# A change to a kernel

A Trainium2 kernel in raw Bass. Each change is traced through the code before it is run; then its result is given, and at the end why.

## The inputs

From the reference program:

~~~python
D_MODEL = 1024
BATCH = 1
SEQ = 512
DEPTH = 1
D_MIX = D_MODEL
ATTN_WIDTH = D_MIX // 2
HEAD_DIM = 64
N_HEADS = ATTN_WIDTH // HEAD_DIM
CONV_WIDTH = D_MIX - ATTN_WIDTH
CONV_GROUPS = CONV_WIDTH // HEAD_DIM
CONV_K = 31
D_IN = 3 * ATTN_WIDTH + N_HEADS + 2 * CONV_WIDTH
D_FF = int(math.ceil((8 * D_MODEL / 3) / 256) * 256)
Q_BLOCK = 128
N_MOD = 6
EPS = 1e-6
DEPTH_2 = 2
N_A_LAYERS = DEPTH_2 // 2
N_B_LAYERS = DEPTH_2 - N_A_LAYERS
M_EXPAND = 2
M_D_INNER = M_EXPAND * D_MODEL
M_HEADDIM = 64
M_HEADS = M_D_INNER // M_HEADDIM
M_GROUPS = 4
M_D_STATE = 128
M_D_CONV = 4
M_CHUNK = 128
M_CONV_DIM = M_D_INNER + 2 * M_GROUPS * M_D_STATE
M_IN_DIM = 2 * M_D_INNER + 2 * M_GROUPS * M_D_STATE + M_HEADS
SB_HEAD_DIM = 64
SB_HEADS = D_MODEL // SB_HEAD_DIM
SB_WIDTH = SB_HEADS * SB_HEAD_DIM
SB_BLOCK = 128
_drawn_inputs = setup_inputs
def setup_inputs(seed=0):
    out = dict(first_inputs(seed))
    for name, value in second_inputs(seed + 1).items():
        if name != "x":
            out[name + "_2"] = value
    return out
def setup_inputs(seed=0):
    import zlib
    import numpy as np
    out = dict(_drawn_inputs(seed))
    spreads = {}
    factors = {'conv_b': 8.0,
     'conv_ln_g': 3.706,
     'conv_ln_b': 8.0,
     'mix_pre_g': 2.847,
     'mix_post_g': 3.576,
     'ffn_pre_g': 2.721,
     'ffn_post_g': 4.053,
     'ada_b': 3.491,
     'ada_b_2': 4.789,
     'norm_g_2': 2.669,
     'm_conv_b_2': 8.0,
     'm_d_2': 11.914,
     'm_norm_g_2': 4.145,
     'kv_ada_b_2': 8.0,
     'kv_norm_g_2': 8.0}
    for name, (base, spread) in spreads.items():
        noise = np.random.default_rng([zlib.crc32(name.encode()), seed]).standard_normal(out[name].shape)
        drawn = base * np.exp(spread * noise) if base else spread * noise
        out[name] = __import__('jax').numpy.asarray(drawn.astype(out[name].dtype))
    for name, factor in factors.items():
        out[name] = (out[name] * factor).astype(out[name].dtype)
    return out
~~~

## The kernel

This version passes the check below. Parts that the changes do not touch are left out, as marked.

~~~python
from contextlib import ExitStack
import numpy as np
import concourse.bass as bass
from concourse import mybir
F32 = mybir.dt.float32
F32R = mybir.dt.float32r
ALU = mybir.AluOpType
ACT = mybir.ActivationFunctionType
AX = mybir.AxisListType
P = 128
S = 512
TB = S // P
D = 1024
KT = D // P
# ... lines 15 to 34 left out
FIRST = {}
# ... lines 36 to 39 left out
COUNT = dict(SEGS)
# ... lines 41 to 45 left out
ADA_FIRST = 10
# ... lines 47 to 56 left out
CST = dict(ident=0, upper=1, neg_after=2, neg_from=3, ones=4)
# ... lines 58 to 70 left out
def build(nc, x_in, panels, ada, vecs, cst, w_f, w_dt, x_kept, ac_rows, out):
    ctx = ExitStack()
    with ctx:
        def sem(name):
            return ctx.enter_context(nc.semaphore(name))
        def sbuf(scope, name, shape, dt=F32):
            return scope.enter_context(nc.sbuf_tensor(name, shape, dt))
# ... lines 78 to 94 left out
        eps = sbuf(ctx, "eps", [P, 1])
        exact = sbuf(ctx, "exact", [P, 4, P], F32R)
        ps = ctx.enter_context(nc.psum_tensor("ps", [P, 8, S], F32))
        MODB = 4
        ident = consts[:, CST["ident"], :]
        ones = consts[:, CST["ones"], :]
# ... lines 101 to 117 left out
        acc_ready = sem("acc_ready")
        mod_done = sem("mod_done")
# ... lines 120 to 125 left out
        mod_read = sem("mod_read")
# ... lines 127 to 131 left out
        def load_ada(e, c, i):
            if c >= ADA_OWN + 2:
                e.wait_ge(acc_ready, at(c - 1, i))
# ... lines 135 to 141 left out
        def split_lo(e, c, i):
            e.wait_ge(hi_split, at(c + 1, i))
            e.tensor_tensor(wlo[:, c % 2, :, :], raw[:, c % 2, :, :], whi[:, c % 2, :, :].bitcast(F32),
                            ALU.subtract).then_inc(lo_split, 1)
        def ada_reduce(e, c, i, sums=None):
# ... lines 147 to 151 left out
            for width, before, done in ((4, ada_mul, ada_add), (2, ada_add, ada_add2), (1, ada_add2, acc_ready)):
                e.wait_ge(before, at(c + 1 - ADA_POOL, i))
                if width == 1 and sums is None:
                    e.wait_ge(mod_done, at(c - 1, i))
# ... lines 156 to 158 left out
        def ada_columns(e, c, i):
            e.wait_ge(acc_ready, at(c + 1, i))
# ... lines 161 to 164 left out
            mm.then_inc(mod_done, 1)
        def ada_direct(e, c):
# ... lines 167 to 172 left out
            mm.then_inc(mod_done, 1)
            e.sem_inc(acc_ready, 1)
        def read_mod(e, a0, a1, bank=MODB):
            e.wait_ge(mod_done, a1)
            lo, hi = 2 * a0, 2 * a1
            e.tensor_tensor(mod[:, lo:hi], ps[:, bank, lo:hi], v("ada_b")[:, lo:hi], ALU.add).then_inc(mod_read, 1)
        PASSES = ((whi, 0), (whi, 1), (wlo, 0))
        def in_panel(e, c, qc, i, src, by_token):
            e.wait_ge(lo_split, at(c + 1, i))
            e.wait_ge(pair_free[qc % 2], qc // 2 + 1 + i)
            for b in range(TB if by_token else 2):
                for k in range(KT):
                    for n, (w, part) in enumerate(PASSES):
                        flags = dict(start=(k == 0 and n == 0), stop=(k == KT - 1 and n == 2))
# ... lines 187 to 194 left out
        def stream(e, name, *, load=False, hi=False, lo=False, keep_last=0):
            c0, n = FIRST[name], COUNT[name]
            def step(i, u):
                if load:
                    load_panel(e, c0 + u + 4, i)
                if hi:
                    split_hi(e, c0 + u + 2, i)
                if lo:
                    split_lo(e, c0 + u + 2, i)
            ahead = 4 if load else 2
            whole = min(n, NPAN - ahead - c0)
            if whole == n:
                pairs(e, n - keep_last, step)
            else:
                for k in range(whole):
                    step(k // 2, k % 2)
        nsem = {k: sem(k) for k in ("bank_done", "kept", "sq_ready", "ss_used", "std_ready", "rs_ready", "spread", "scaled",
                                    "x_new0", "x_new1", "h0_ready", "hi_ready", "lo_ready", "coef_ready", "out_ready",
# ... lines 213 to 219 stand in the diff
            for name, n in used.items():
                done[name] += n
            return lambda name, count: (nsem[name], base[name] + count)
# ... lines 223 to 245 stand in the diff
            def bank_written(e, j):
                if j < KT - 1:
                    e.wait_ge(*no("bank_done", j + 1))
                else:
                    e.wait_ge(panels_used, last + 1)
            def on_pe(pe, part):
                for j, b in enumerate(ORDER):
# ... lines 253 to 275 stand in the diff
                    if j >= 3:
                        act.wait_ge(*no("ss_used", j - 2))
                    act.activation(sq[:, j % 3, :], ps[:, k, :], ACT.Square).then_inc(N["sq_ready"], 1)
                token_std(act, no, 0, ORDER[0])
                split_hi(act, last + 2, 0)
                for j, k in enumerate(ORDER):
                    act.wait_ge(*no(f"x_new{j % 2}", j // 2 + 1))
                    if j >= 1:
# ... lines 284 to 293 stand in the diff
                dve.wait_ge(*no("kept", KT))
                dve.wait_ge(*no("spread", 1))
                for j, k in enumerate(ORDER):
                    dve.tensor_tensor(y[:, k, :], y[:, k, :], ps[:, ORDER[0], :], ALU.mult).then_inc(N["scaled"], 1)
# ... lines 298 to 307 stand in the diff
            def on_pool(pool):
                for j in range(0, KT, 2):
# ... lines 310 to 316 stand in the diff
            def coefs(dve):
                dve.scalar_tensor_tensor(out=coef[:, slot, :], in0=m(sc), scalar=1.0, in1=gain, op0=ALU.add,
                                         op1=ALU.mult).then_inc(N["coef_ready"], 1)
            def on_dve(dve, k0=0, k1=KT):
                if k0 == 0:
                    dve.wait_ge(*no("coef_ready", 1))
                def lo(k):
                    dve.wait_ge(*no("hi_ready", k + 1))
                    dve.scalar_tensor_tensor(out=tlo[:, k, :], in0=h0[:, k % 2, :], scalar=m(sh)[:, k:k + 1],
                                             in1=thi[:, k, :].bitcast(F32), op0=ALU.add,
                                             op1=ALU.subtract).then_inc(N["lo_ready"], 1)
                for k in range(k0, k1):
                    if k >= 2:
                        dve.wait_ge(*no("lo_ready", k - 1))
                    dve.scalar_tensor_tensor(out=h0[:, k % 2, :], in0=x[:, k, :], scalar=coef[:, slot, k:k + 1], in1=rs,
                                             op0=ALU.mult, op1=ALU.mult).then_inc(N["h0_ready"], 1)
                    if k > k0:
                        lo(k - 1)
                lo(k1 - 1)
            def on_act(act, k0=0, k1=KT):
                for k in range(k0, k1):
                    act.wait_ge(*no("h0_ready", k + 1))
                    act.activation(thi[:, k, :], h0[:, k % 2, :], ACT.Identity,
                                   bias=m(sh)[:, k:k + 1]).then_inc(N["hi_ready"], 1)
            def on_pe(pe, c, qc):
                pe.wait_ge(pair_free[qc % 2], qc // 2 + 1)
                pe.wait_ge(lo_split, c + 1)
                for k in range(KT):
                    pe.wait_ge(*no("lo_ready", k + 1))
                    for b in range(2):
                        for n, (w, part) in enumerate(PASSES):
                            mm = pe.matmul(ps[:, 2 * (qc % 2) + b, :], w[:, c % 2, 2 * k + b, :],
                                           (thi, tlo)[part][:, k, :], start=(k == 0 and n == 0),
                                           stop=(k == KT - 1 and n == 2), skip_group_check=True)
                mm.then_inc(panels_used, 1)
            def all_low(e):
                e.wait_ge(*no("lo_ready", KT))
            return dict(coefs=coefs, dve=on_dve, act=on_act, pe=on_pe, all_low=all_low)
        read_counts = {(0, ADA_FIRST): 1, (10, 12): 2, (12, 20): 3, (20, 41): 4, (41, 54): 5, (54, 56): 6}
# ... lines 356 to 402 left out
        with ExitStack() as seg:
            first = sbuf(seg, "first", [P, ADA_OWN, KT, 256])
            xsq = sbuf(seg, "xsq", [P, 3, S])
# ... lines 406 to 419 left out
            with nc.Block() as block:
# ... lines 421 to 438 left out
                def _(act):
# ... lines 440 to 444 left out
                    for k in range(KT):
                        if k >= 3:
                            act.wait_ge(xss, k - 2)
                        act.activation(xsq[:, k % 3, :], x[:, k, :], ACT.Square).then_inc(xsq_ready, 1)
                    act.wait_ge(xss, KT)
                    act.wait_ge(pair_free[0], 1)
                    act.activation(rs0[:], ps[:, 0, :], ACT.Sqrt, bias=eps[:, 0:1], scale=1.0 / D).then_inc(x_std, 1)
# ... lines 452 to 463 left out
                def _(dve):
                    dve.memset(eps[:], EPS).then_inc(pair_free[0], 1)
                    dve.memset(coef[:], 0.0).then_inc(pair_free[1], 1)
                    dve.sem_inc(acc_ready, ADA_OWN)
# ... lines 468 to 470 left out
                    for c in range(ADA_FIRST):
                        if c == 3:
                            dve.wait_ge(x_std, 1)
                            dve.reciprocal(rs0[:], rs0[:]).then_inc(x_rs, 1)
                        src = landing(c)
                        counted = first_acc if c < ADA_OWN else acc_ready
                        if c % 2 in slot_user:
                            dve.wait_ge(mod_done, slot_user[c % 2] + 1)
# ... lines 479 to 502 left out
                def _(pe):
                    pe.wait_ge(ada_chain, 1)
                    pe.wait_ge(setup, 32)
                    for c in range(ADA_OWN):
# ... lines 507 to 515 left out
                        mm.then_inc(mod_done, 1)
# ... lines 517 to 519 left out
            with nc.Block() as block:
# ... lines 521 to 527 left out
                def _(dve):
                    read_mod(dve, 0, ADA_FIRST)
                    dve.wait_ge(mod_read, read_counts[(0, ADA_FIRST)])
                    head["coefs"](dve)
                    head["dve"](dve)
        with ExitStack() as kept:
            macc = sbuf(kept, "macc", [P, 8, 256])
            with ExitStack() as seg:
# ... lines 536 to 564 left out
                a0, w0 = ADA_FIRST, FIRST["wo"]
# ... lines 566 to 594 left out
                post1 = post_norm("mix_post", "g1", y1, room[:, 0:3, :], w0 + 3, late=(12, 20, lambda a: macc[:, a - 12, :]))
                pre1 = pre_norm(v("ffn_pre"), "sc2", "sh2", hhi, hlo, room[:, 3:5, :], ps[:, ORDER[1], :])
                with nc.Block() as block:
                    @block.sync
                    def _(sp):
# ... lines 600 to 602 left out
                        for kind, j in ((one[0], int(one[1:])) for one in order):
                            if kind == "a":
                                if j < 14:
                                    sp.wait_ge(mod_done, j - 1)
# ... lines 607 to 612 left out
                    def _(pool):
                        pool.tensor_tensor(sel[:], ident[:, 0:H1], ident[:, 32:32 + H1], ALU.add).then_inc(A["sel"], 1)
# ... lines 615 to 623 left out
                    def _(pe):
# ... lines 625 to 714 left out
                        def mean():
                            pe.wait_ge(A["tap"], len(TAPS))
                            pe.wait_ge(mod_read, read_counts[(10, 12)])
# ... lines 718 to 720 left out
                        def variance():
                            pe.wait_ge(A["centred"], CT)
                            for j in range(CT):
                                pe.wait_ge(A["sq"], j + 1)
# ... lines 725 to 727 left out
                        for n in range(NU + 3):
# ... lines 729 to 736 left out
                            if n in (13, 14):
                                if n == 13:
                                    pe.wait_ge(lo_split, w0 + 1)
# ... lines 740 to 769 left out
                        for r in range(1, 3):
                            pe.wait_ge(lo_split, w0 + r + 1)
# ... lines 772 to 777 left out
                        pe.wait_ge(lo_split, w0 + 4)
# ... lines 779 to 782 left out
                    def _(act):
                        for s in range(DENSE):
                            pair = s % 2
                            bank = ps[:, 2 * pair:2 * pair + 2, :]
# ... lines 787 to 789 left out
                            elif s == 4:
                                act.activation(qhi[:, 0:2, :], bank, ACT.Copy, scale=scale).then_inc(A["qkhi"], 1)
                            elif s == 5:
                                act.activation(khi[:, 0:2, :], bank, ACT.Copy).then_inc(A["qkhi"], 1)
# ... lines 794 to 832 left out
                        for n in range(NU + 4):
                            if n >= 7 and n % 4 == 3:
                                out_hi((n - 7) // 4)
                            if n < NU:
# ... lines 837 to 840 left out
                                for e in range(2):
                                    ins = act.activation(pm[:, n % 3, e, 0:nk], ps[:, 2 + e, 0:nk], ACT.Exp,
                                                         bias=nmx[:, 2 * n + e:2 * n + e + 1],
# ... lines 844 to 847 left out
                            if n in (16, 17):
                                for j in (2 * n - 32, 2 * n - 31):
                                    act.wait_ge(A["centred"], j + 1)
                                    act.activation(lsq[:, j, :], cv[:, j, :], ACT.Square).then_inc(A["sq"], 1)
# ... lines 852 to 856 left out
                        act.activation(lrs[:], ps[:, 4, :], ACT.Sqrt, bias=eps[:, 0:1], scale=1.0 / AW).then_inc(A["std"], 1)
                        split_hi(act, w0 + 2, 0)
                        act.wait_ge(panels_used, 10)
                        for j in range(CT):
                            act.wait_ge(A["scaled"], j + 1)
                            act.activation(lsq[:, j, :], cv[:, j, :], ACT.Silu, bias=v("ln_b", j)).then_inc(A["silu"], 1)
# ... lines 863 to 870 left out
                    def _(dve):
# ... lines 872 to 876 left out
                        for s in range(DENSE):
                            pair = s % 2
                            bank = ps[:, 2 * pair:2 * pair + 2, :]
# ... lines 880 to 898 left out
                            if s == 4:
# ... lines 900 to 909 left out
                                dve.tensor_tensor_scan(ncum, ones[0:H1, 0:1].to_broadcast([H1, S]), nlf, 0.0,
# ... lines 911 to 918 left out
                        def take_half(H):
# ... lines 920 to 929 left out
                            if b == 1:
                                split_lo(dve, c + 2, 0)
# ... lines 932 to 935 left out
                        for n in range(NU + 4):
# ... lines 937 to 942 left out
                            if 1 <= n <= NU:
                                dve.wait_ge(A["exp"], n)
                                dve.reciprocal(rinv[:, 2 * n - 2:2 * n], rsum[:, 2 * n - 2:2 * n]).then_inc(A["rinv"], 1)
                            if n in HALF_AT:
# ... lines 947 to 952 stand in the diff
                            if n == NU:
                                dve.wait_ge(A["mean"], 1)
                                for j in range(CT):
# ... lines 956 to 960 left out
                        dve.reciprocal(lrs[:], lrs[:]).then_inc(A["rstd"], 1)
# ... lines 962 to 964 left out
                                                     op0=ALU.mult, op1=ALU.mult).then_inc(A["scaled"], 1)
                        split_lo(dve, w0 + 2, 0)
                        for j in range(CT):
# ... lines 968 to 975 stand in the diff
                        dve.wait_ge(mod_read, read_counts[(12, 20)])
                        pre1["coefs"](dve)
                        pre1["dve"](dve)
        with ExitStack() as kept:
            macc2 = sbuf(kept, "macc2", [P, 9, 256])
            fg = sbuf(kept, "fg", [P, 2, S])
            def sums(a):
                if a < 50:
                    return macc2[:, a - 41, :]
                return fg[:, (a - 50) // 2, (a % 2) * 256:(a % 2) * 256 + 256]
            with ExitStack() as seg:
# ... lines 987 to 992 left out
                c0, q0, a0 = FIRST["ffn_in"], 10, 20
                parts = [(0, ADA_C2 - a0), (ADA_C2 - a0, FT - 1)]
                with nc.Block() as block:
                    @block.sync
                    def _(sp):
                        pairs(sp, FT - 1, lambda i, r: (load_panel(sp, c0 + r + 4, i), load_ada(sp, a0 + r + 2, i)))
                        load_panel(sp, c0 + 5, (FT - 2) // 2)
                    @block.gpsimd
                    def _(pool):
                        for lo, hi in parts:
                            pairs(pool, hi - lo, lambda i, r, lo=lo: ada_reduce(pool, a0 + lo + r, i))
# ... lines 1004 to 1012 left out
                    def _(dve):
                        def step(i, r):
# ... lines 1015 to 1025 left out
                            split_lo(dve, c0 + r + 2, i)
                        pairs(dve, FT, step)
                        read_mod(dve, 20, 41)
                    @block.tensor
                    def _(pe):
                        pairs(pe, FT - 1, lambda i, r: (in_panel(pe, c0 + 1 + r, q0 + 1 + r, i, (hhi, hlo), False),
                                                        ada_columns(pe, a0 + r, i)))
                c0 = FIRST["ffn_out"]
                last = c0 + COUNT["ffn_out"] - 1
                post2 = post_norm("ffn_post", "g2", y_place[:, 0:KT, :], y_place[:, 8:11, :], last, late=(41, 54, sums))
                pre2 = pre_norm(v("norm2", 0, KT), "msc", "msh", hhi, hlo, y_place[:, 11:13, :],
                                ps[:, ORDER[1], :])
                with nc.Block() as block:
# ... lines 1039 to 1049 left out
                    def _(pool):
                        for a in range(41, 54):
                            ada_reduce(pool, a, 0, sums(a))
                        post2["pool"](pool)
                    @block.scalar
                    def _(act):
                        act.activation(warm[:], ones[:, 0:1], ACT.Sqrt)
                        stream(act, "ffn_out", hi=True, keep_last=1)
                        post2["act"](act)
# ... lines 1059 to 1065 stand in the diff
                    @block.tensor
                    def _(pe):
                        def panel(c, i, k):
                            pe.wait_ge(lo_split, at(c + 1, i))
# ... lines 1070 to 1073 left out
                        def product(c, i, kt, b, k2):
                            for j, (w, part) in enumerate(PASSES):
                                src = (fhi, flo)[part]
                                mm = pe.matmul(ps[:, b, :], w[:, c % 2, k2 * 8 + b, :],
                                               src[:, kt, :] if isinstance(i, int) else src[:, bass.ds(kt + i * 4, 1), :],
                                               start=kt == 0 and j == 0, stop=kt == FT - 1 and j == 2,
                                               skip_group_check=True)
# ... lines 1081 to 1085 left out
                        panel(last - 1, 0, FT - 4)
                        pe.wait_ge(lo_split, last + 1)
                        post2["pe"](pe, lambda b: [product(last, 0, FT - 2 + k2, b, k2) for k2 in range(2)][1])
                        pre2["pe"](pe, FIRST["xbc"], 32)
        with ExitStack() as seg:
# ... lines 1091 to 1100 left out
            G = {k: sem("g_" + k) for k in ("z", "gated", "sq", "ss", "std", "rs", "scaled", "hi", "lo")}
            c0, q0 = FIRST["xbc"], 32
            with ExitStack() as tmp:
# ... lines 1104 to 1112 left out
                with nc.Block() as block:
# ... lines 1114 to 1123 left out
                    def _(act):
                        act.activation(aneg[:, 0:1], v("a_log"), ACT.Exp).then_inc(dt_seq, 1)
                        def step(i, r):
                            pair = (q0 + r) % 2
                            act.wait_ge(panels_used, at(c0 + r + 1, i))
                            for b in range(2):
# ... lines 1130 to 1132 left out
                                act.activation(xbc[:, bass.ds(t, 1), :], ps[:, 2 * pair + b, :], ACT.Identity,
                                               bias=vec[:, bass.ds(bc, 1)],
# ... lines 1135 to 1212 left out
            def norm_part(dve, g):
                dve.wait_ge(G["std"], g + 1)
                dve.reciprocal(state[:, g, :], state[:, g, :]).then_inc(G["rs"], 1)
# ... lines 1216 to 1220 left out
            def lo_part(dve, g):
                for t in range(4 * g, 4 * g + 4):
                    hi, lo = hi_lo(t)
                    dve.wait_ge(G["hi"], t + 1)
                    dve.tensor_tensor(lo, xbc[:, t, :], hi.bitcast(F32), ALU.subtract).then_inc(G["lo"], 1)
# ... lines 1226 to 1229 left out
            with ExitStack() as tmp:
# ... lines 1231 to 1248 left out
                xsq = seg_t[:].rearrange("p a h t -> p a (h t)")
# ... lines 1250 to 1253 left out
                with nc.Block() as block:
                    @block.sync
                    def _(sp):
                        sp.wait_ge(rows_stored, 16 * TB)
                        sp.wait_ge(x_stored, 16)
                        for n in range(NN):
# ... lines 1260 to 1264 left out
                            sp.dma_start(bc[:, n % 2, :, :],
                                         ac_rows[b * HB:(b + 1) * HB, c * P:(c + 1) * P].unsqueeze(0)
                                         .to_broadcast([P, HB, P])).then_inc(M[f"bc{n % 2}"], 16)
# ... lines 1268 to 1273 left out
                    def _(pe):
# ... lines 1275 to 1291 left out
                        def squares(g):
                            if g >= 2:
                                pe.wait_ge(G["std"], g - 1)
                            for t in range(4 * g, 4 * g + 4):
                                pe.wait_ge(G["sq"], t + 1)
# ... lines 1297 to 1363 left out
                        def m_panel(k):
# ... lines 1365 to 1370 left out
                            for j in range(4):
                                parts = hi_lo(4 * g + j)
                                if half == 0:
                                    pe.wait_ge(G["lo"], 4 * g + j + 1)
# ... lines 1375 to 1377 left out
                        def m_part(k, j, f):
                            half, g = divmod(k, MG)
                            for n, (wt, part) in enumerate(PASSES):
                                mm = pe.matmul(ps[:, 4 * half + f, :], wt[:, (cm + k) % 2, 4 * j + f, :],
                                               hi_lo(4 * g + j)[part], start=(g == 0 and j == 0 and n == 0),
                                               stop=(g == MG - 1 and j == 3 and n == 2), skip_group_check=True)
# ... lines 1384 to 1386 left out
                        for k in range(2 * MG - 1):
                            m_panel(k)
                            for t in {4: (0, 1), 5: (2, 3)}.get(k, ()):
                                token_sums(pe, no, 0, t, xsq, 0)
                        k = 2 * MG - 1
                        pe.wait_ge(lo_split, cm + k + 1)
                        for f in range(4):
# ... lines 1394 to 1403 stand in the diff
                        act.wait_ge(M["cols_c"], 3)
                        act.wait_ge(M["wend0"], 1)
                        act.activation(dend[:], dend[:], ACT.Exp).then_inc(M["ends"], 1)
# ... lines 1407 to 1420 left out
                        def group_squares(g):
                            for t in range(4 * g, 4 * g + 4):
# ... lines 1423 to 1425 left out
                                act.activation(gsq[:, t % 4, :], xbc[:, t, :], ACT.Square).then_inc(G["sq"], 1)
                        def x_square(act, t):
# ... lines 1428 to 1430 left out
                            act.activation(xsq[:, t % 2, :], x[:, t, :], ACT.Square).then_inc(nsem["sq_ready"], 1)
                        def group_std(g):
                            act.wait_ge(G["ss"], 4 * g + 4)
                            act.activation(state[:, g, :], ps[:, 4 + g % 2, :], ACT.Sqrt, bias=eps[:, 0:1],
# ... lines 1435 to 1497 left out
                    def _(dve):
# ... lines 1499 to 1504 left out
                        def difference(n):
# ... lines 1506 to 1515 left out
                            if c:
                                dve.wait_ge(M["grow"], n + 1 - NB)
                                dve.tensor_tensor(ce[:, n % 2, :, :], ce[:, n % 2, :, :],
                                                  xbc[:, MT + MG + b // 2, c * P:(c + 1) * P].unsqueeze(1)
                                                  .to_broadcast([P, HB, P]), ALU.mult).then_inc(M["ce"], 1)
# ... lines 1521 to 1585 left out
                        def x_step(t):
# ... lines 1587 to 1592 left out
                            dve.scalar_tensor_tensor(out=x[:, t, :], in0=ps[:, t, :], scalar=m("mg")[:, t:t + 1],
                                                     in1=x[:, t, :], op0=ALU.mult,
                                                     op1=ALU.add).then_inc(nsem["x_new1"], 1)
# ... lines 1596 to 1603 left out
        with ExitStack() as seg:
# ... lines 1605 to 1624 left out
            pre4 = pre_norm(v("norm2", KT, KT), "ssc", "ssh", h2hi, h2lo, h0, ps[:, 7, :], slot=2)
            fin = counting(bank_done=KT - 1, x_new1=KT, sq_ready=KT, ss_used=KT, std_ready=1, rs_ready=1, spread=1,
                           out_ready=KT, out_stored=16 * KT)
            fsq = v2[:].rearrange("p a (b s) -> p (a b) s", b=2)
# ... lines 1629 to 1640 left out
            with nc.Block() as block:
                @block.sync
                def _(sp):
# ... lines 1644 to 1657 left out
                    sp.dma_start(x[:], x_kept).then_inc(x_back, 16)
                    for k in range(KT):
                        sp.wait_ge(*fin("out_ready", k + 1))
                        sp.dma_start(out[ORDER[k]], y[:, ORDER[k], :]).then_inc(nsem["out_stored"], 16)
# ... lines 1662 to 1667 stand in the diff
                        nk = (n % TB + 1) * P
                        pool.wait_ge(B["rest"], n + 1)
                        pool.tensor_tensor(sig[:, n % 3, :, 0:nk], sig[:, n % 3, :, 0:nk],
                                           rest[:, n % 2, :, S - nk + 1:S + 1], ALU.mult).then_inc(B["am"], 1)
                @block.tensor
                def _(pe):
                    pre3["pe"](pe, c0, q0)
                    for j in range(1, 9):
# ... lines 1676 to 1682 stand in the diff
                        t, qb = divmod(n, TB)
                        nk = (qb + 1) * P
                        nw = max(nk, 2 * P)
# ... lines 1686 to 1692 left out
                        for u, (q, k) in enumerate(((qhi, khi), (qhi, klo), (qlo, khi))):
                            for e in range(2):
                                r0 = HD * e
                                pe.matmul(ps[:, 2 + e, 0:nw], q[r0:r0 + HD, t % QS, qb * P:nk],
                                          k[r0:r0 + HD, t, 0:nw], start=u == 0, stop=False, skip_group_check=True)
                        for e in range(2):
                            mm = pe.matmul(ps[:, 2 + e, qb * P:nk], ident_r, exact[:, CST["neg_from"], :],
                                           start=False, stop=True, skip_group_check=True)
                        mm.then_inc(B["z_done"], 1)
                    def turn(n):
# ... lines 1703 to 1705 left out
                        for e in range(2):
                            for kb in range(n % TB + 1):
                                mm = pe.transpose(ps[:, 5 + e, kb * P:(kb + 1) * P],
                                                  sig[:, n % 3, e, kb * P:(kb + 1) * P], ident)
                        mm.then_inc(B["t_done"], 1)
                    def values(n):
                        t, qb = divmod(n, TB)
                        pe.wait_ge(B["amt"], n + 1)
                        if n == TB:
                            pe.wait_ge(mod_read, read_counts[(54, 56)])
# ... lines 1716 to 1745 left out
                    def out_part(r, b, k2i):
                        for u, (w, part) in enumerate(PASSES):
                            mm = pe.matmul(ps[:, b, :], w[:, (sb0 + r) % 2, k2i * 8 + b, :],
# ... lines 1749 to 1751 left out
                                           skip_group_check=True)
# ... lines 1753 to 1805 left out
                    pe.wait_ge(lo_split, sb0 + 4)
                    pe.wait_ge(B["olo"], 8)
                    for j, b in enumerate(ORDER):
# ... lines 1809 to 1817 stand in the diff
                def _(act):
                    pre3["act"](act)
                    for j in range(9):
                        pair = (q0 + j) % 2
                        act.wait_ge(panels_used, c0 + j + 1)
                        bank = ps[:, 2 * pair:2 * pair + 2, :]
                        if 4 <= j < 8:
                            r = j - 4
                            act.activation(v2[:, :, r * 256:(r + 1) * 256],
                                           bank.rearrange("p a (b c) -> p (a b) c", b=2),
                                           ACT.Copy).then_inc(pair_free[pair], 1)
                        elif j < 4:
                            act.activation(khi[:, 2 * j:2 * j + 2, :], bank, ACT.Copy).then_inc(B["khi"], 1)
                        else:
                            act.activation(qhi[:, 0:2, :], bank, ACT.Copy, scale=scale).then_inc(B["qhi"], 1)
                        split_hi(act, c0 + j + 2, 0)
                        if j < 2:
                            pre4["act"](act, 4 * j, 4 * j + 4)
                    act.wait_ge(acc_ready, NADA)
# ... lines 1837 to 1876 left out
                    act.activation(warm[:], ones[:, 0:1], ACT.Sqrt)
# ... lines 1878 to 1880 left out
                    for j, k in enumerate(ORDER):
                        act.wait_ge(*fin("x_new1", j + 1))
                        act.activation(fsq[:, j, :], x[:, k, :], ACT.Square).then_inc(nsem["sq_ready"], 1)
                    token_std(act, fin, 0, ORDER[0])
                @block.vector
                def _(dve):
                    pre3["coefs"](dve)
                    pre4["coefs"](dve)
                    pre3["dve"](dve)
                    split_lo(dve, c0 + 1, 0)
                    dve.memset(zero[:], 0.0).then_inc(B["zero"], 1)
                    dve.memset(rest[:, :, :, S:S + 1], 1.0).then_inc(B["zero"], 1)
                    for j in range(9):
                        pair = (q0 + j) % 2
                        bank = ps[:, 2 * pair:2 * pair + 2, :]
                        if j < 4:
                            dve.wait_ge(B["khi"], j + 1)
                            dve.tensor_tensor(klo[:, 2 * j:2 * j + 2, :], bank,
                                              khi[:, 2 * j:2 * j + 2, :].bitcast(F32),
                                              ALU.subtract).then_inc(pair_free[pair], 1)
                        elif j == 8:
                            dve.wait_ge(B["qhi"], 1)
                            dve.scalar_tensor_tensor(out=qlo[:, 0:2, :], in0=bank, scalar=scale,
                                                     in1=qhi[:, 0:2, :].bitcast(F32), op0=ALU.mult,
                                                     op1=ALU.subtract).then_inc(pair_free[pair], 1)
# ... lines 1906 to 1912 stand in the diff
                        name, i, b, c = half_of(mh)
                        if name == "z":
                            slot = (2 * i + b) % 4
# ... lines 1916 to 1924 left out
                        if b == 1:
                            split_lo(dve, c + 2, 0)
                    def gate(t):
# ... lines 1928 to 1937 left out
                    for n in range(NU + 6):
                        if n < NU:
                            nk = (n % TB + 1) * P
                            dve.wait_ge(B["keep"], n + 1)
                            for e in range(2):
                                turned = rest[:, n % 2, e, S - nk:S][:, ::-1]
                                scan = dve.tensor_tensor_scan(turned, turned, zero[:, 0:1].to_broadcast([P, nk]),
# ... lines 1945 to 1948 left out
                        if n >= 7 and (n - 3) % 4 == 0:
                            gate((n - 3) // 4 - 1)
# ... lines 1951 to 1955 left out
                    for j, k in enumerate(ORDER):
                        if j < KT - 1:
                            dve.wait_ge(*fin("bank_done", j + 1))
                        else:
                            dve.wait_ge(panels_used, sb0 + 4)
                        dve.scalar_tensor_tensor(out=x[:, k, :], in0=ps[:, k, :], scalar=m("sg")[:, k:k + 1],
                                                 in1=x[:, k, :], op0=ALU.mult,
                                                 op1=ALU.add).then_inc(nsem["x_new1"], 1)
                    token_rs(dve, fin, 0)
                    dve.wait_ge(*fin("x_new1", KT))
                    dve.wait_ge(*fin("spread", 1))
                    for k in ORDER:
                        dve.scalar_tensor_tensor(out=y[:, k, :], in0=x[:, k, :], scalar=v("final", k),
                                                 in1=ps[:, ORDER[0], :], op0=ALU.mult,
                                                 op1=ALU.mult).then_inc(nsem["out_ready"], 1)
# ... lines 1971 to 2045 left out
~~~

## The check

Each version is built for the chip and then run in the instruction-level simulator with its race detector on. The run must end, and the outputs must be finite and agree with the reference within bounds. A version can fail by a data race, a semaphore race, a deadlock, NaN or inf, wrong values, a read of memory that it has not written, or a refusal by the build. The simulator fills memory that was never written with NaN and refuses most reads of bytes that still belong to an earlier tile.

## Change 1, to the kernel above

~~~diff
--- before.py
+++ after.py
@@ -213,7 +213,7 @@
                                     "out_stored")}
         done = {k: 0 for k in nsem}
         warm = sbuf(ctx, "warm", [P, 1])
-        rsq = sbuf(ctx, "rsq", [P, 2, TB])
+        rsq = sbuf(ctx, "rsq", [P, P])
         ORDER = [7, 6, 0, 1, 2, 3, 4, 5]
         def counting(**used):
             base = dict(done)
@@ -223,23 +223,24 @@
         def token_sums(pe, no, s, j, sq, bank):
             pe.wait_ge(*no("sq_ready", s * KT + j + 1))
             for b in range(TB):
-                mm = pe.matmul(ps[:, bank, b:b + 1], sq[:, (s * KT + j) % sq.shape[1], b * P:(b + 1) * P], ones[:, 0:1], start=j == b == 0,
-                               stop=j == KT - 1, skip_group_check=True)
+                mm = pe.matmul(ps[32 * b:32 * b + 32, bank, 0:P], ones[:, 0:32],
+                               sq[:, (s * KT + j) % sq.shape[1], b * P:(b + 1) * P], start=j == 0, stop=j == KT - 1,
+                               skip_group_check=True)
             mm.then_inc(nsem["ss_used"], 1)
         def token_std(act, no, s, bank):
             act.wait_ge(*no("ss_used", (s + 1) * KT))
-            act.activation(rsq[:, s, :], ps[:, bank, 0:TB], ACT.Sqrt, bias=eps[:, 0:1],
+            act.activation(rsq[:], ps[:, bank, 0:P], ACT.Sqrt, bias=eps[:, 0:1],
                            scale=1.0 / D).then_inc(nsem["std_ready"], 1)
         def token_rs(dve, no, s):
             dve.wait_ge(*no("std_ready", s + 1))
-            dve.reciprocal(rsq[:, s, :], rsq[:, s, :]).then_inc(nsem["rs_ready"], 1)
+            dve.reciprocal(rsq[:], rsq[:]).then_inc(nsem["rs_ready"], 1)
         def spread(pe, no, s, bank):
             pe.wait_ge(*no("rs_ready", s + 1))
             for b in range(TB):
-                mm = pe.matmul(ps[:, bank, b * P:(b + 1) * P], rsq[:, s, b:b + 1].to_broadcast([P, P]), ident, start=True,
-                               stop=True)
+                mm = pe.matmul(ps[:, bank, b * P:(b + 1) * P], ones[32 * b:32 * b + 1, :], rsq[32 * b:32 * b + 1, :],
+                               start=True, stop=True)
             mm.then_inc(nsem["spread"], 1)
-        def post_norm(post, gate, y, sq, last, late=None):
+        def post_norm(post, gate, y, sq, last, late):
             N = nsem
             no = counting(bank_done=KT - 1, kept=KT, sq_ready=2 * KT, ss_used=2 * KT, std_ready=2, rs_ready=2, spread=2,
                           scaled=KT, x_new0=KT // 2, x_new1=KT // 2, coef_ready=1)
@@ -253,23 +254,28 @@
                     part(b).then_inc(N["bank_done"] if j < KT - 1 else panels_used, 1)
                     if j == 2:
                         pe.wait_ge(*no("kept", 1))
+                        token_sums(pe, no, 0, 0, sq, ORDER[0])
                     if j >= 2:
-                        token_sums(pe, no, 0, j - 2, sq, ORDER[0])
-                for j in (KT - 2, KT - 1):
-                    token_sums(pe, no, 0, j, sq, ORDER[0])
+                        token_sums(pe, no, 0, j - 1, sq, ORDER[0])
+                token_sums(pe, no, 0, KT - 1, sq, ORDER[0])
                 spread(pe, no, 0, ORDER[0])
                 pe.wait_ge(*no("kept", KT))
-                if late:
-                    a0, a1, sums = late
-                    pe.wait_ge(acc_ready, a1)
-                    for a in range(a0, a1):
-                        for b in range(2):
-                            mm = pe.matmul(ps[:, MODB, 2 * a + b:2 * a + b + 1], sums(a)[:, b * P:(b + 1) * P],
-                                           ones[:, 0:1], start=True, stop=True)
-                        mm.then_inc(mod_done, 1)
+                a0, a1, sums = late
+                more = a1 - a0 - KT
+                def columns(a):
+                    pe.wait_ge(acc_ready, a + 1)
+                    for b in range(2):
+                        mm = pe.matmul(ps[:, MODB, 2 * a + b:2 * a + b + 1], sums(a)[:, b * P:(b + 1) * P],
+                                       ones[:, 0:1], start=True, stop=True)
+                    mm.then_inc(mod_done, 1)
+                for a in range(a0, a0 + more):
+                    columns(a)
                 for j in range(KT):
                     token_sums(pe, no, 1, j, sq, ORDER[1])
+                    if a0 + more + j < a1 - 1:
+                        columns(a0 + more + j)
                 spread(pe, no, 1, ORDER[1])
+                columns(a1 - 1)
             def on_act(act):
                 for j, k in enumerate(ORDER):
                     bank_written(act, j)
@@ -284,10 +290,13 @@
                         act.wait_ge(*no("ss_used", KT + j - 2))
                     act.activation(sq[:, (KT + j) % 3, :], x[:, k, :], ACT.Square).then_inc(N["sq_ready"], 1)
                 token_std(act, no, 1, ORDER[1])
-            def on_dve(dve):
+            def coefs(dve):
                 dve.tensor_tensor(coef[:, 0, :], v(post), m(gate), ALU.mult).then_inc(N["coef_ready"], 1)
                 dve.wait_ge(*no("coef_ready", 1))
+            def on_dve(dve):
                 for j, k in enumerate(ORDER):
+                    if j == 2:
+                        split_lo(dve, last + 1, 0)
                     dve.wait_ge(*no("sq_ready", j + 1))
                     dve.tensor_scalar(y[:, k, :], ps[:, k, :], coef[:, 0, k:k + 1], None, ALU.mult).then_inc(N["kept"], 1)
                 token_rs(dve, no, 0)
@@ -298,10 +307,9 @@
                     if j % 2:
                         dve.wait_ge(*no("scaled", j + 1))
                         dve.tensor_tensor(x[:, k, :], x[:, k, :], y[:, k, :], ALU.add).then_inc(N["x_new1"], 1)
-                if late:
-                    read_mod(dve, late[0], late[1])
                 split_lo(dve, last + 2, 0)
                 token_rs(dve, no, 1)
+                read_mod(dve, late[0], late[1])
                 dve.wait_ge(*no("spread", 2))
                 for r in range(2):
                     dve.wait_ge(*no(f"x_new{r}", KT // 2))
@@ -310,7 +318,7 @@
                     k = ORDER[j]
                     pool.wait_ge(*no("scaled", j + 1))
                     pool.tensor_tensor(x[:, k, :], x[:, k, :], y[:, k, :], ALU.add).then_inc(N["x_new0"], 1)
-            return dict(pe=on_pe, act=on_act, dve=on_dve, pool=on_pool)
+            return dict(pe=on_pe, act=on_act, coefs=coefs, dve=on_dve, pool=on_pool)
         def pre_norm(gain, sc, sh, thi, tlo, h0, rs, slot=1):
             N = nsem
             no = counting(coef_ready=1, h0_ready=KT, hi_ready=KT, lo_ready=KT)
@@ -947,6 +955,9 @@
                                 take_half(HALF_AT[n])
                             if n == 11:
                                 read_mod(dve, 10, 12)
+                            if n == 12:
+                                dve.wait_ge(mod_read, read_counts[(10, 12)])
+                                post1["coefs"](dve)
                             if n < NU:
                                 conv_taps(dve, done_taps, done_taps + UNIT_TAPS[n])
                                 done_taps += UNIT_TAPS[n]
@@ -968,8 +979,7 @@
                             dve.wait_ge(A["chi"], j + 1)
                             dve.tensor_tensor(hlo[:, CT + j, :], lsq[:, j, :], hhi[:, CT + j, :].bitcast(F32),
                                               ALU.subtract).then_inc(A["clo"], 1)
-                        for r in range(3, 5):
-                            split_lo(dve, w0 + r, 0)
+                        split_lo(dve, w0 + 3, 0)
                         dve.sem_inc(pair_free[0], 1)
                         dve.sem_inc(pair_free[1], 2)
                         post1["dve"](dve)
@@ -1059,7 +1069,9 @@
                         pre2["act"](act)
                     @block.vector
                     def _(dve):
-                        stream(dve, "ffn_out", lo=True, keep_last=1)
+                        dve.wait_ge(mod_read, read_counts[(20, 41)])
+                        post2["coefs"](dve)
+                        stream(dve, "ffn_out", lo=True, keep_last=2)
                         post2["dve"](dve)
                         pre2["coefs"](dve)
                         pre2["dve"](dve)
@@ -1394,10 +1406,9 @@
                             for j in range(4):
                                 mm = m_part(k, j, f)
                             mm.then_inc(nsem["bank_done"] if f < 3 else panels_used, 1)
-                            if f >= 2:
-                                token_sums(pe, no, 0, f + 2, xsq, 0)
-                        for t in (6, 7):
-                            token_sums(pe, no, 0, t, xsq, 0)
+                            if f >= 1:
+                                token_sums(pe, no, 0, f + 3, xsq, 0)
+                        token_sums(pe, no, 0, 7, xsq, 0)
                         spread(pe, no, 0, 7)
                     @block.scalar
                     def _(act):
@@ -1662,6 +1673,7 @@
                     sp.wait_ge(*fin("out_stored", 16 * KT))
                 @block.gpsimd
                 def _(pool):
+                    pre4["all_low"](pool)
                     for r in range(2):
                         ada_reduce(pool, NADA - 2 + r, 0)
                     for n in range(NU):
@@ -1676,7 +1688,7 @@
                         if j == 8:
                             pre4["all_low"](pe)
                         in_panel(pe, c0 + j, q0 + j, 0, (h2hi, h2lo) if j == 8 else (hhi, hlo), 4 <= j < 8)
-                        if j == 3:
+                        if j == 6:
                             for r in range(2):
                                 ada_columns(pe, NADA - 2 + r, 0)
                     def logits(n):
@@ -1809,9 +1821,11 @@
                         for k2i in range(2):
                             mm = out_part(3, b, k2i)
                         mm.then_inc(nsem["bank_done"] if j < KT - 1 else panels_used, 1)
+                        if j == 2:
+                            token_sums(pe, fin, 0, 0, fsq, ORDER[0])
                         if j >= 3:
-                            token_sums(pe, fin, 0, j - 3, fsq, ORDER[0])
-                    for j in range(KT - 3, KT):
+                            token_sums(pe, fin, 0, j - 2, fsq, ORDER[0])
+                    for j in range(KT - 2, KT):
                         token_sums(pe, fin, 0, j, fsq, ORDER[0])
                     spread(pe, fin, 0, ORDER[0])
                 @block.scalar
@@ -1906,7 +1920,7 @@
                         split_lo(dve, c0 + j + 2, 0)
                         if j < 2:
                             pre4["dve"](dve, 4 * j, 4 * j + 4)
-                        if j == 4:
+                        if j == 7:
                             read_mod(dve, NADA - 2, NADA)
                     dve.wait_ge(B["zero"], 2)
                     def turn_half(mh):
~~~

### Trace

1. Hunks in order.
 - `rsq` changes from [P,2,TB] to [P,P].
 - `token_sums` writes `ps[32*b:32*b+32, bank, 0:P]` with `ones[:, 0:32]` stationary. `token_std` and `token_rs` use all of `rsq`. `spread` uses rows 32b of `ones` and `rsq`.
 - `post_norm` PE: sums come one bank earlier, and the late ada columns (bank 4, `mod_done`) are interleaved with the second sums.
 - `post_norm` DVE: `coefs` is separate, `split_lo(last+1)` is at j==2, and `read_mod` follows `token_rs`.
 - post1 coefs run at n==12, and one `split_lo` remains before post1. post2 coefs run before the stream, which has keep_last=2.
 - The mamba output sums and the final sums come earlier.
 - Pool gets `pre4["all_low"]`. The last two ada columns move from j==3 to j==6, and their `read_mod` from j==4 to j==7.

2. Sums arithmetic. `ones[:, 0:32]` is K=128, M=32, and the moving operand is 128 tokens. Rows 32b..32b+31 of the bank each receive the sum of squares for token block b. The output starts are 0, 32, 64 and 96, legal column tiles. The four writes cover all 128 partitions and columns 0:P, exactly what `token_std` reads, so no unwritten byte is read.

3. Does `start=j == 0` for every b destroy a sibling group? The Trainium skill's PSUM page makes the cleared region bank × written quadrants. Each b has its own quadrant, so b=1 does not clear b=0. At j=1..7 the bits are set and the matmuls add. Closed by the output slice `32 * b:32 * b + 32`.

4. Spread. `ones[32b:32b+1, :]` is [1,128] and `rsq[32b:32b+1, :]` is [1,128], both starting on partition 32b. The result puts `rsq`'s row on all 128 partitions in columns bP..bP+127. Values are right if the `ones` constant is a full block; its fill is left out, but `ones[:, 0:1]` and `ones[0:H1, 0:1]` treat it as ones, and CST gives it a whole index. Each matmul is a single group, so the bits cleared by the next `start=True` are not needed.

5. Do four spread matmuls collide? They use row groups 0, 32, 64 and 96 and all write one bank on all quadrants. The Trainium skill's PSUM page warns that TensorE writes from different row tiles into one bank × quadrant can raise a collision. Nothing but queue order separates these four. Their column ranges are disjoint, so no byte conflicts; whether the simulator flags row-tile overlap is not shown. This stays open as the main risk.

6. One `rsq` for s=0 and s=1. ACT's second write waits `ss_used` at 2*KT. Those increments come from PE sums issued after `spread(pe, no, 0, ORDER[0])`, and the TensorE page states that matmuls complete in program order, so the first spread has read `rsq`. DVE's first reciprocal precedes that spread through `rs_ready`. Closed.

7. Post PE order. At j=2, after `kept` 1, sums 0 and 1 run; j=3 gives sum 2; j=7 gives 6; then 7. Sum 1 waits for `sq_ready` 2, whose square needs `bank_done` 2, given after part j=1. Sum 6 needs bank_done 7, also already given. Bank 7 is free because ACT squared it (`sq_ready` 1) and DVE copied it (`kept` 1). ACT's three-slot waits `ss_used, j - 2` are met sooner than before. No cycle.

8. Late columns. post1: more = 20-12-8 = 0; columns 12..18 follow sums 0..6, then 19 after spread. post2: more = 13-8 = 5; 41..45, then 46..52, then 53. All once, in order. Bank 4 is ORDER[6]'s data, and `kept` KT is waited first. Sums are in bank 6, so the columns' `start=True` clears nothing of theirs. DVE does `token_rs` 1 before `read_mod`, so the PE's second spread, then column a1-1, then `mod_done` a1 can all proceed. The opposite order would deadlock; this one does not. The read waits for the last column, so PE and DVE do not meet in bank 4.

9. Split counts. `split_lo(c)` waits `hi_split` c+1 and raises `lo_split` to c+1. ffn_out has 22/2 = 11 panels; keep_last=2 gives u=0..8, the last split being c0+10 = last. PE needs `lo_split` last+1, which is met. At j==2 DVE splits last+1; ACT's stream with keep_last=1 already made hi last+1. Then `split_lo(last+2)` follows as before. In post1, `split_lo(w0 + 3)` gives w0+4, PE's last wait. ACT's hi split of w0+4 is in left-out lines, but post1's ACT body splits only last+2, and the old DVE waited for w0+4 before post1, so it lies before. The sync queue may wait longer for last+1's split, yet reaching j==2 needs only two banks and their squares. Closed.

10. Early coefs. g1 is chunks 8..11, if each vector takes four chunks; the wait for read count 2 after `read_mod(dve, 10, 12)` covers it. g2 is chunks 20..23, covered by count 4. They write `coef[:, 0, :]`, while pre1 uses slot 1. `coef_ready` bases run post1, pre1, post2, pre2, the order of execution. Each `coefs` waits its own increment before the scalar is used.

11. Mamba sums. k=4 and 5 give t=0..3. f=1,2,3 give t=4,5,6, then 7. Sum 4 at f=1 needs bank 4, finished at f=0; sum 6 at f=3 needs bank 6, finished at f=2. The accumulator is bank 0, apart from banks 4..7. The spread into bank 7 follows `sq_ready` 8, after DVE's x_step read.

12. Final sums: j=2 gives 0, j=3..7 give 1..5, the loop gives 6 and 7. Sum 5 at j=7 uses the sixth bank, already done. All eight occur once; `fsq` has eight slots.

13. Last ada pair. Pool waits for pre4's lows, which DVE and ACT finish in their j=0,1 trips with no need of Pool. Then `acc_ready` 55 and 56 follow; the wait `mod_done` c-1 needs 53 and 54, done in post2. PE's columns follow panel j=6; panel 7's low split comes from DVE's j=6 trip, before `read_mod` at j==7, so DVE is not blocking PE. `values` at n==TB waits for `mod_read` (54,56), still reached. Sync's lines here are left out, but `load_ada(55)` needs only `acc_ready` 54, already reached. No cycle.

14. Space: `rsq` grows from 32 to 512 bytes per partition, a small growth.

15. Weighing: counts, bank reuse and queue order all close. The riskiest new access is `spread`'s four row groups into one bank. Their bytes are disjoint, and in `post_norm` the next reader waits on the last matmul's `spread` increment. It is a hardware hazard that the simulator may or may not report. The forecast is a pass, with a PSUM bank conflict there as the leading alternative.

Verdict before the run: it passes the check (chance of passing: 66 in 100).

### Result

The version failed with a data race.

~~~text
PsumBankConflict: PSUM bank conflict (core 0): PE WRITE(ps) and the earlier PE WRITE(ps) both use PSUM bank 7, partitions 0-31, and nothing orders them: the earlier instruction is PE instruction #1213 and engine PE is only synchronized with PE instructions through #1212. PSUM collision: two Tensor Engine matmuls from different row tiles (stationary operands at SBUF partitions 0 and 32, tiling mode 32x128) write the same PSUM bank quadrant (partitions 0-127 and 0-127) without ordering. The PE array runs different row tiles of one tiling mode concurrently; on trn2 this is NRT error 1004 (PSUM_COLLISION) at 4 or more fp32 columns per matmul and silently wrong sums at 1-2 columns.
Prior Instruction I-1825 :  PE Matmult wait:S[rs_ready]>=1 out=[dt.float32@ps_set+3584:[[4096, 128], [1, 128]]] in=[dt.float32@rsq_set:[[128, 1], [1, 128]], dt.float32@consts_set+512:[[640, 1], [1, 128]]] start_tensor_calc=True stop_tensor_calc=True tile_size=(32, 128) tile_position=(0, 0) 
Current Instruction I-1826 :  PE Matmult out=[dt.float32@ps_set+3712:[[4096, 128], [1, 128]]] in=[dt.float32@rsq_set+4096:[[128, 1], [1, 128]], dt.float32@consts_set+20992:[[640, 1], [1, 128]]] start_tensor_calc=True stop_tensor_calc=True tile_size=(32, 128) tile_position=(32, 0) 
~~~

## Trying a fix

Step 5 found it: in `spread`, b=0 and b=1 (instructions I-1825, I-1826) read stationary rows 0 and 32, distinct 32x128 row tiles, and write bank 7 unordered. All four need one row tile; selecting rows through 128-row `ident` columns supplies it.

~~~diff
--- before.py
+++ after.py
@@ -238,5 +238,5 @@
             pe.wait_ge(*no("rs_ready", s + 1))
             for b in range(TB):
-                mm = pe.matmul(ps[:, bank, b * P:(b + 1) * P], ones[32 * b:32 * b + 1, :], rsq[32 * b:32 * b + 1, :],
+                mm = pe.matmul(ps[:, bank, b * P:(b + 1) * P], ident[:, 32 * b:32 * b + 1].to_broadcast([P, P]), rsq[:],
                                start=True, stop=True)
             mm.then_inc(nsem["spread"], 1)
~~~

Column 32b of `ident`, broadcast, picks row 32b of `rsq` for every output partition, so values stay the same while all four matmuls use 128 rows and one row tile. `rsq` is written whole and should be finite, so the zero products add nothing. A broadcast stationary operand was already used before the change. `token_sums` uses different column tiles and disjoint quadrants. The remaining risk is a later fault among the moved splits, columns or coefs, hidden until now. Chance of passing: 85 in 100.

The patched version passed the check.

The run confirms that the conflict in `spread` is gone and that nothing behind it fails the check; the patched version was not run on a chip. The patch cures the fault for every caller of `spread`, giving up only the one-row operand slices. "All four need one row tile" is too strong: separate banks, or a completion wait between the matmuls, would also keep row tiles apart. The patch takes `ident` to be the identity matrix; its fill is in left-out lines, and the matching outputs bear that out.

## Why change 1 failed

The deciding rule is on the PSUM page of the Trainium skill: two TensorE writes from different row tiles of one tiling mode into one bank × quadrant collide, and queue order is not enough. The page measured error 1004 at 4 or more fp32 columns. Here there are 128, so the fault would be met on a chip as well (the version was not run on one). Before change 1, `rsq[:, s, b:b + 1].to_broadcast([P, P])` with `ident` contracted all 128 partitions, so the four matmuls of `spread` did not use separate row tiles.

The trace in hindsight. Step 5 reached the exact place and the right rule, then left the matter open with "whether the simulator flags row-tile overlap is not shown". The stated check includes a race detector, and the result reports this PSUM bank conflict as a data race. The PSUM page says outright that different row tiles may not access one bank at the same time, so the printed code already supported a finding.

Step 15 repeated the error by resting on "Their bytes are disjoint" and on the reader's wait for the last matmul. Neither orders the four writers, and disjoint columns do not help within a quadrant.

Step 3 holds: the four sums of `token_sums` contract all 128 partitions and write different quadrants, so they are column tiles, which may share a bank.

Step 13 has a false number: `split_lo(dve, c0 + j + 2, 0)` makes panel 7's low split in DVE's j=5 trip, and the j=6 trip makes panel 8's. Both still come before `read_mod` at j==7, so the step's finding of no cycle there is unaffected, and the patched version ran to the end.

To carry over. When a change slices matmul operands so that matmuls with no completion wait between them start at different 32-partition groups, check whether their outputs share a PSUM bank and quadrant. Disjoint columns and PE queue order do not protect different row tiles of one tiling mode there.
